# Two-layer trunk of gated matrix-memory and linear-recurrent blocks with RMS norms

A Trainium2 kernel in Tile, and a series of changes to it. Each change is traced through the code, then its result is given.

The host lays the weights out as units of two halves; each unit is loaded by DMA, and each half is split into high and low F32R parts H and L by ScalarE and VectorE three halves ahead and consumed by TensorE matmuls, mostly into "acc" tiles in PSUM. When a chunk's last half is done, its post function evacuates the accumulator and usually appends a generator with the remaining vector, scalar and transpose work to the queue `bg`. After each half `pump` adds credit and advances only `bg[0]`; a numeric yield is charged against the credit and a `yield None` ends that pump. `require` runs the queue until a named key is set. Most intermediate tiles share single-slot tags such as "sA" to "sF" of the pool `work`, so the order in which the code first writes them decides which tile waits for which.

## The inputs

The reference program's inputs, by name, type and shape:

~~~text
x: float32 [1, 256, 2048]
norm_g: float32 [2, 2048]
w_in: float32 [2, 2048, 12304]
i_bias: float32 [2, 8]
f_bias: float32 [2, 8]
qk_conv: float32 [2, 4, 2048]
head_norm_g: float32 [2, 2048]
lru_conv_w: float32 [2, 4, 2048]
lru_conv_b: float32 [2, 2048]
w_a: float32 [2, 8, 256, 256]
b_a: float32 [2, 2048]
w_x: float32 [2, 8, 256, 256]
b_x: float32 [2, 2048]
lam: float32 [2, 2048]
w_out: float32 [2, 4096, 2048]
final_g: float32 [2048]
~~~

## The kernel

This version passes the check below.

~~~python
from collections import deque
from contextlib import ExitStack
import concourse.bass as bass
import concourse.tile as tile
from concourse import mybir
from concourse.masks import make_identity
from concourse._compat import with_exitstack
F32 = mybir.dt.float32
F32R = mybir.dt.float32r
AF = mybir.ActivationFunctionType
ALU = mybir.AluOpType
AX = mybir.AxisListType
PSUM = bass.MemoryType.PSUM
P = 128
D = 2048
T = 256
KT = D // P
DEPTH = 2
NH = 8
NG = 4
EPS = 1e-6
DK_SCALE = 128.0 ** -0.5
C_QK, C_V, C_O, C_Z, C_XB, C_ZB = 0, 2048, 4096, 6144, 8208, 10256
O_NG, O_HG, O_QKW, O_LW, O_LB, O_BA, O_BX, O_LAM, NPAR = 0, 16, 32, 96, 160, 176, 192, 208, 224
AHEAD = 3
def _plan():
    plan = []
    for l in range(DEPTH):
        for g in range(NG):
            fill = [("out", l, g - 1, c) for c in range(4)] if g > 0 else []
            late = [("in", l, "zb", 0)]
            plan += [("in", l, "o", g)] + (late if g == 1 else []) + [("in", l, "v", g), ("in", l, "qk", g)]
            plan += fill[0:1] + [("in", l, "xb", g)] + fill[1:2] + [("in", l, "z", g), ("gate", l, g)]
            if g > 0:
                plan += fill[2:3] + [("in", l, "zb", g)] + fill[3:4]
        if l + 1 < DEPTH:
            plan += [("out", l, NG - 1, c) for c in range(4)]
        else:
            plan.append(("last", l, NG - 1))
    return plan
@with_exitstack
def tile_trunk(ctx, tc, x, xt, par, gw, gb, ws, final_g, out):
    nc = tc.nc
    V, S, G, PE = nc.vector, nc.scalar, nc.gpsimd, nc.tensor
    const = ctx.enter_context(tc.tile_pool(name="const", bufs=1))
    wraw = ctx.enter_context(tc.tile_pool(name="wraw", bufs=3))
    wsp = ctx.enter_context(tc.tile_pool(name="wsp", bufs=4))
    act = ctx.enter_context(tc.tile_pool(name="act", bufs=1))
    work = ctx.enter_context(tc.tile_pool(name="work", bufs=1))
    small = ctx.enter_context(tc.tile_pool(name="small", bufs=2))
    dram = ctx.enter_context(tc.tile_pool(name="dram", bufs=1, space=bass.MemoryType.DRAM))
    ps_main = ctx.enter_context(tc.tile_pool(name="ps_main", bufs=2, space=PSUM))
    ps_aux = ctx.enter_context(tc.tile_pool(name="ps_aux", bufs=4, space=PSUM))
    def aux(name):
        return ps_aux.tile([P, 512], F32, tag="aux", name=name)
    warm = const.tile([P, 1], F32, name="warm")
    V.memset(warm, 0.0)
    S.copy(out=warm, in_=warm)
    x_acc = act.tile([P, 2, D], F32, tag="xacc", name="x_acc")
    xT_parts = []
    xtv = xt.rearrange("(k p) t -> p k t", p=P)
    xv = x.rearrange("(tt p) c -> p tt c", p=P)
    pars = const.tile([P, DEPTH, NPAR], F32, name="pars")
    S.dma_start(out=pars[:, 0, 0:16], in_=par[:, 0:16])
    S.dma_start(out=pars[:, 0, 16:NPAR], in_=par[:, 16:NPAR])
    S.dma_start(out=pars[:, 1, :], in_=par[:, NPAR : 2 * NPAR])
    XTAGS = ("sA", "sC", "sD", "sE")
    def load_xt(c, b):
        if b == 0:
            xT_parts.append(work.tile([P, 4, T], F32, tag=XTAGS[c], name=f"xp{c}"))
        k = 4 * c + 2 * b
        nc.sync.dma_start(out=xT_parts[c][:, 2 * b : 2 * b + 2, :], in_=xtv[:, k : k + 2, :])
    def load_x(c):
        if c == 0:
            nc.sync.dma_start(out=gbs, in_=gb.rearrange("h (l c) -> h l c", l=DEPTH))
            for l in range(DEPTH):
                nc.sync.dma_start(out=gwr[l], in_=gw[l])
            new_ss()
        cs = slice(512 * c, 512 * c + 512)
        nc.sync.dma_start(out=x_acc[:, :, cs], in_=xv[:, :, cs])
        square_sum(c)
        if c == 3:
            st["x_in"] = True
    gbs = const.tile([NH, DEPTH, 2], F32, name="gbs")
    gwr = [small.tile([P, KT, 16], F32, tag="gwr", name=f"gwr{l}") for l in range(DEPTH)]
    ident = const.tile([P, P], F32, name="ident")
    make_identity(nc, ident)
    ones = const.tile([P, P], F32, name="ones")
    G.memset(ones, 1.0)
    epst = const.tile([P, 1], F32, name="epst")
    G.memset(epst, EPS)
    gwp = const.tile([P, KT, 104], F32R, name="gwp")
    G.memset(gwp.bitcast(F32), 0.0)
    def tt_(o, a, b, op):
        return V.tensor_tensor(out=o, in0=a, in1=b, op=op)
    def stt(o, a, s, b, op0, op1):
        return V.scalar_tensor_tensor(out=o, in0=a, scalar=s, in1=b, op0=op0, op1=op1)
    def ts_(o, a, s1, op0, s2=None, op1=None):
        if s2 is None:
            return V.tensor_scalar(out=o, in0=a, scalar1=s1, scalar2=None, op0=op0)
        return V.tensor_scalar(out=o, in0=a, scalar1=s1, scalar2=s2, op0=op0, op1=op1)
    def log1p_exp_half(x_, tl):
        z = tl("z")
        stt(z, x_, -1.0, x_, ALU.mult, ALU.min)
        S.activation(out=z, in_=z, func=AF.Exp)
        d = tl("d")
        ts_(d, z, 2.0, ALU.add)
        V.reciprocal(out=d, in_=d)
        s = tl("s")
        tt_(s, z, d, ALU.mult)
        s2 = z
        tt_(s2, s, s, ALU.mult)
        p = d
        ts_(p, s2, 1.0 / 15, ALU.mult)
        for c in (13, 11, 9, 7, 5, 3):
            stt(p, p, 1.0 / c, s2, ALU.add, ALU.mult)
        stt(p, p, 1.0, s, ALU.add, ALU.mult)
        return p
    sp4 = const.tile([P, DEPTH, 16], F32, name="sp4")
    sp8 = const.tile([P, DEPTH, 16], F32, name="sp8")
    lam = pars[:, :, O_LAM : O_LAM + 16]
    def tl_lam(nm):
        return small.tile([P, DEPTH, 16], F32, tag=f"lam_{nm}", name=f"lam_{nm}", bufs=1)
    def lam_gen():
        ql = log1p_exp_half(lam, tl_lam)
        nl = tl_lam("n")
        ts_(nl, lam, -4.0, ALU.mult, 0.0, ALU.max)
        stt(sp4, ql, 8.0, nl, ALU.mult, ALU.add)
        ts_(sp8, sp4, -2.0, ALU.mult)
        yield 1.5
    def order(ins, prev):
        tc.add_manual_dep(ins.ins, prev.ins.name,
                          mybir.DependencyInfo(mybir.DependencyClass.NoSync, mybir.DependencyReason.DATA),
                          reason="one table load for each group of functions")
    bg = deque()
    def pump(budget):
        st["credit"] = min(st["credit"] + budget, budget)
        while bg and st["credit"] > 0:
            try:
                c = next(bg[0])
            except StopIteration:
                bg.popleft()
                continue
            if c is None:
                break
            st["credit"] -= c
    def require(key):
        while key not in st:
            try:
                next(bg[0])
            except StopIteration:
                bg.popleft()
    def drain():
        while bg:
            for _ in bg.popleft():
                pass
    halves = []
    st = {"nload": 0, "credit": 0.0}
    def load_unit(n):
        raw = wraw.tile([P, 2048], F32, tag="raw", name="raw")
        u = st["nload"]
        st["nload"] += 1
        if n < 4:
            w = 512 if n == 0 else 1024
            for o in range(0, 2048, w):
                if o % 1024 == 0:
                    load_xt(n, o // 1024)
                nc.sync.dma_start(out=raw[:, o : o + w], in_=ws[u][:, o : o + w])
        else:
            nc.sync.dma_start(out=raw, in_=ws[u])
        return raw
    def add_unit(mms, before=None, after=None):
        box = {}
        for i in range(2):
            halves.append(dict(box=box, i=i, mm=mms[i], split=None,
                               before=before if i == 0 else None, after=after if i == 1 else None))
    def prepare(hf):
        n = len(xT_parts) if hf["i"] == 0 else 1
        if hf["i"] == 0:
            hf["box"]["raw"] = load_unit(n)
            if n < 4:
                split_xT(0, n, xT_parts[n], range(4 * n, 4 * n + 4))
            if 4 <= st["nload"] < 8:
                load_x(st["nload"] - 4)
        r = hf["box"]["raw"][:, 1024 * hf["i"] : 1024 * hf["i"] + 1024]
        H = wsp.tile([P, 1024], F32R, tag="H", name="wH")
        L = wsp.tile([P, 1024], F32R, tag="L", name="wL")
        w = 1024 if n else 512
        for o in range(0, 1024, w):
            S.copy(out=H[:, o : o + w], in_=r[:, o : o + w])
            tt_(L[:, o : o + w], r[:, o : o + w], H.bitcast(F32)[:, o : o + w], ALU.subtract)
        hf["split"] = (H, L)
    def mm_a(acc, aH, aL, k0, first, last):
        def f(H, L):
            Hv = H.rearrange("p (k c) -> p k c", k=2)
            Lv = L.rearrange("p (k c) -> p k c", k=2)
            a_H, a_L, ps = aH(), aL(), acc()
            for k in range(2):
                kt = k0 + k
                for t in range(2):
                    tsl = slice(P * t, P * t + P)
                    s = first and k == 0
                    e = last and k == 1
                    PE.matmul(ps[:, t, :], a_H[:, kt, tsl], Hv[:, k, :], start=s, stop=False)
                    PE.matmul(ps[:, t, :], a_H[:, kt, tsl], Lv[:, k, :], start=False, stop=False)
                    PE.matmul(ps[:, t, :], a_L[:, kt, tsl], Hv[:, k, :], start=False, stop=e)
        return f
    def mm_b(acc, k0, first, last):
        def f(H, L):
            Hv = H.rearrange("p (k c) -> p k c", k=4)
            Lv = L.rearrange("p (k c) -> p k c", k=4)
            ps = acc()
            xs = st["x"]
            for k in range(4):
                kt = k0 + k
                for ct in range(2):
                    csl = slice(P * ct, P * ct + P)
                    s = first and k == 0
                    e = last and k == 3
                    PE.matmul(ps[:, ct, :], Hv[:, k, csl], xs[:, kt].rearrange("p a t -> p (a t)"),
                              start=s, stop=False, skip_group_check=True)
                    PE.matmul(ps[:, ct, T : 2 * T], Lv[:, k, csl], xs[:, kt, 0, :], start=False, stop=e,
                              skip_group_check=True)
        return f
    def chunk_in(l, kind, g, postfn, beforefn=None):
        def make_acc():
            box = {}
            def acc():
                if "t" not in box:
                    box["t"] = ps_main.tile([P, 2, 512], F32, tag="acc", name="acc")
                return box["t"]
            return acc
        if kind in ("qk", "xb", "zb"):
            for s_ in range(2):
                acc = make_acc()
                for u in range(2):
                    mms = [mm_b(acc, 8 * u + 4 * i, u == 0 and i == 0, u == 1 and i == 1) for i in range(2)]
                    add_unit(mms, after=(lambda acc=acc, s_=s_: postfn(acc(), s_)) if u == 1 else None)
        else:
            acc = make_acc()
            for u in range(4):
                mms = [mm_a(acc, lambda: st["x"][:, :, 0], lambda: st["x"][:, :, 1], 4 * u + 2 * i,
                            u == 0 and i == 0, u == 3 and i == 1) for i in range(2)]
                add_unit(mms, before=beforefn if u == 0 else None,
                         after=(lambda: postfn(acc())) if u == 3 else None)
    def bc(ap2, n):
        return ap2.unsqueeze(1).to_broadcast([P, n, T])
    def rms_stats(l):
        ss = st["ss"]
        ms = small.tile([P, 2], F32, tag="ms", name="ms")
        V.tensor_reduce(out=ms, in_=ss, axis=AX.X, op=ALU.add)
        rstd = small.tile([P, 2], F32, tag="rstd", name="rstd")
        S.activation(out=rstd, in_=ms, func=AF.Sqrt, bias=epst, scale=1.0 / D)
        V.reciprocal(out=rstd, in_=rstd)
        st["rstd", l] = rstd
    def rms_bcast(l):
        rstd = st["rstd", l]
        dg = work.tile([P, 2, P], F32, tag="sF", name="dg")
        for t in range(2):
            ts_(dg[:, t, :], ident, rstd[:, t : t + 1], ALU.mult)
        ps = aux("ps_rb")
        PE.matmul(ps[:, 0:T], ones, dg.rearrange("p t c -> p (t c)"), start=True, stop=True)
        rb = small.tile([P, T], F32, tag="rb", name="rb", bufs=1)
        V.tensor_copy(out=rb, in_=ps[:, 0:T])
        st["rb", l] = rb
    def new_ss():
        st["ss"] = small.tile([P, 2, 4], F32, tag="ss", name="ss", bufs=1)
    def square_sum(c):
        for t in range(2):
            junk = work.tile([P, 512], F32, tag="sF", name="junk")
            S.activation(out=junk, in_=x_acc[:, t, 512 * c : 512 * c + 512], func=AF.Square,
                         accum_out=st["ss"][:, t, c : c + 1])
    def conv(padt, o, ct, wcol, l, bias, oc=None):
        oc = ct if oc is None else oc
        wv = pars[:, l, wcol : wcol + 4]
        if bias is None:
            S.activation(out=o[:, oc, :], in_=padt[:, ct, 0:T], func=AF.Copy, scale=wv[:, 0:1])
        else:
            S.activation(out=o[:, oc, :], in_=padt[:, ct, 0:T], func=AF.Identity, scale=wv[:, 0:1], bias=bias)
        for j in range(1, 4):
            stt(o[:, oc, :], padt[:, ct, j : j + T], wv[:, j : j + 1], o[:, oc, :], ALU.mult, ALU.add)
    def evac_b(l, o, acc):
        require(("rb", l))
        S.copy(out=o, in_=acc[:, :, 0:T])
        tt_(o, o, acc[:, :, T : 2 * T], ALU.add)
        tt_(o, o, bc(st["rb", l], 2), ALU.mult)
        st["credit"] -= 1.2
    def evac_pad(l, acc):
        padt = work.tile([P, 2, 260], F32, tag="pad", name="padt", bufs=2)
        G.memset(padt[:, :, 0:3], 0.0)
        evac_b(l, padt[:, :, 3 : 3 + T], acc)
        return padt
    nG_d = [dram.tile([NH, T], F32, name=f"nG_d{l}") for l in range(DEPTH)]
    def gates(l):
        gr = gwr[l]
        for s in range(2):
            hs, ls = slice(32 * s, 32 * s + 8), slice(64 + 32 * s, 72 + 32 * s)
            S.copy(out=gwp[:, :, hs], in_=gr[:, :, 8 * s : 8 * s + 8])
            tt_(gwp[:, :, ls], gr[:, :, 8 * s : 8 * s + 8], gwp.bitcast(F32)[:, :, hs], ALU.subtract)
    def gates_mm(l):
        ps = aux("ps_g")
        o = ps[0:104, 0:T]
        for kt in range(KT):
            PE.matmul(o, gwp[:, kt, :], st["x"][:, kt, 0, :], start=kt == 0, stop=False)
            PE.matmul(o, gwp[:, kt, :], st["x"][:, kt, 1, :], start=False, stop=kt == KT - 1)
        st["ps_g"] = ps
    def gates_gen(l):
        ps, rb = st["ps_g"], st["rb", l]
        def sc(nm):
            return small.tile([NH, T], F32, tag=f"sc_{nm}", name=f"sc_{nm}", bufs=1)
        gi, x_ = sc("i"), sc("f")
        t_ = sc("z")
        tt_(x_, ps[32:40, 0:T], rb[32:40, :], ALU.mult)
        tt_(t_, ps[96:104, 0:T], rb[96:104, :], ALU.mult)
        stt(x_, x_, gbs[:, l, 1:2], t_, ALU.add, ALU.add)
        t_ = sc("s")
        tt_(gi, ps[0:8, 0:T], rb[0:8, :], ALU.mult)
        tt_(t_, ps[64:72, 0:T], rb[64:72, :], ALU.mult)
        tt_(gi, gi, t_, ALU.add)
        yield 0.6
        q = log1p_exp_half(x_, sc)
        yield 4
        ts_(q, q, -2.0, ALU.mult)
        stt(x_, x_, 0.0, q, ALU.min, ALU.add)
        Fc = sc("z")
        V.tensor_tensor_scan(out=Fc, data0=ones[0:NH, 0:1].to_broadcast([NH, T]), data1=x_, initial=0.0, op0=ALU.mult, op1=ALU.add)
        sT = small.tile([64, T], F32, tag="sT", name="sT", bufs=1)
        G.memset(sT, 0.0)
        stt(sT[0:8, :], gi, gbs[:, l, 0:1], Fc, ALU.add, ALU.subtract)
        Gm = sc("s")
        V.tensor_tensor_scan(out=Gm, data0=sT[0:8, :], data1=sT[0:8, :], initial=0.0, op0=ALU.max, op1=ALU.max)
        stt(sT[32:40, :], Fc, -1.0, Gm, ALU.mult, ALU.subtract)
        nG = sc("d")
        ts_(nG, Gm, -1.0, ALU.mult)
        nc.gpsimd.dma_start(out=nG_d[l], in_=nG)
        st["sT"] = sT
        yield 3
    def gates_tr(l):
        sT = st["sT"]
        yield None
        yield None
        pt = aux("ps_sT")
        for t in range(2):
            PE.transpose(out=pt[:, 64 * t : 64 * t + 64], in_=sT[:, P * t : P * t + P], identity=ident[0:64, 0:64])
        ptv = pt[:, 0:128].rearrange("p (t c) -> p t c", t=2)
        aT = small.tile([P, 2, NH], F32, tag="aT", name="aT", bufs=1)
        em = small.tile([P, 2, NH], F32, tag="em", name="em", bufs=1)
        V.tensor_copy(out=aT, in_=ptv[:, :, 0:8])
        S.activation(out=em, in_=ptv[:, :, 32:40], func=AF.Exp)
        st["aT", l], st["em", l] = aT, em
        yield 0.3
    def e_gen(l, g):
        nb = small.tile([P, 2, T], F32, tag="nb", name="nb", bufs=1)
        src = nG_d[l][2 * g : 2 * g + 2, :].rearrange("h t -> (h t)").partition_broadcast(P)
        nc.gpsimd.dma_start(out=nb.rearrange("p h t -> p (h t)"), in_=src)
        yield None
        yield None
        E = small.tile([P, 2, 384], F32, tag="E", name="E", bufs=1)
        aT = st["aT", l]
        for h in range(2):
            hd = 2 * g + h
            ts_(E[:, h, 0:256], nb[:, h, :], aT[:, 0, hd : hd + 1], ALU.add, 0.0, ALU.min)
            ts_(E[:, h, 256:384], nb[:, h, 128:256], aT[:, 1, hd : hd + 1], ALU.add, 0.0, ALU.min)
        yield 0.7
        S.activation(out=E, in_=E, func=AF.Exp)
        for h in range(2):
            for o in (0, 256):
                G.affine_select(out=E[:, h, o : o + 128], in_=E[:, h, o : o + 128], pattern=[[1, 128]],
                                compare_op=ALU.is_ge, fill=0.0, base=0, channel_multiplier=-1)
        st["E", l, g] = E
        yield 0.1
    def mm3(o, aH, aL, bH, bL, first=True, last=True):
        PE.matmul(o, aH, bH, start=first, stop=False)
        PE.matmul(o, aH, bL, start=False, stop=False)
        PE.matmul(o, aL, bH, start=False, stop=last)
    def o_post(l, g, acc):
        if g > 0:
            require(("lru", l, g - 1))
        so = work.tile([P, 2, 512], F32, tag="sA", name="so")
        require(("rstd", l))
        rstd = st["rstd", l]
        for t in range(2):
            S.activation(out=so[:, t, :], in_=acc[:, t, :], func=AF.Sigmoid, scale=rstd[:, t : t + 1])
        st["so", l, g] = so
    def v_post(l, g, acc):
        vH = work.tile([P, 2, 2, 258], F32R, tag="sB", name="vH")
        vL = work.tile([P, 2, 2, 258], F32R, tag="sF", name="vL")
        require(("rstd", l))
        rstd = st["rstd", l]
        G.memset(vH.bitcast(F32)[:, :, :, 256:258], 1.0)
        G.memset(vL.bitcast(F32)[:, :, :, 256:258], 0.0)
        for t in range(2):
            av = acc[:, t, :].rearrange("p (h c) -> p h c", h=2)
            S.activation(out=vH[:, t, :, 0:256], in_=av, func=AF.Copy, scale=rstd[:, t : t + 1])
            stt(vL[:, t, :, 0:256], av, rstd[:, t : t + 1], vH.bitcast(F32)[:, t, :, 0:256], ALU.mult, ALU.subtract)
        st["v", l, g] = (vH, vL)
        bg.append(e_gen(l, g))
    def qk_post(l, g, acc, h):
        padt = evac_pad(l, acc)
        def gen():
            qc = work.tile([P, 2, T], F32, tag="c4", name="qc", bufs=2)
            sg = work.tile([P, 2, T], F32, tag="sC", name="qsg")
            for ct in range(2):
                conv(padt, qc, ct, O_QKW + 4 * (8 * ct + 2 * g + h), l, None)
                yield 1.2
            S.activation(out=sg, in_=qc, func=AF.Sigmoid)
            tt_(qc, qc, sg, ALU.mult)
            yield 0.6
            q = work.tile([P, 2, 2, T], F32R, tag="xcs", name="qks")
            S.copy(out=q[:, :, 0, :], in_=qc)
            tt_(q[:, :, 1, :], qc, q.bitcast(F32)[:, :, 0, :], ALU.subtract)
            yield 0.6
            yield None
            yield None
            yield None
            yield None
            E, em, so, (vH, vL) = st["E", l, g], st["em", l], st["so", l, g], st["v", l, g]
            ps = aux("ps_S")
            for o_, ss_, ts__ in ((0, slice(0, 128), slice(0, 256)), (256, slice(128, 256), slice(128, 256))):
                mm3(ps[:, o_ : o_ + ts__.stop - ts__.start], q[:, 1, 0, ss_], q[:, 1, 1, ss_],
                    q[:, 0, 0, ts__], q[:, 0, 1, ts__])
            Pt = work.tile([P, 384], F32, tag="Pt", name="Pt")
            stt(Pt, ps[:, 0:384], DK_SCALE, E[:, h, :], ALU.mult, ALU.mult)
            PH = work.tile([P, 384], F32R, tag="sD", name="PH")
            PL = work.tile([P, 384], F32R, tag="sC", name="PL")
            S.copy(out=PH, in_=Pt)
            tt_(PL, Pt, PH.bitcast(F32), ALU.subtract)
            yield 1.0
            yield None
            yield None
            yield None
            if h == 0:
                st["hh", l, g] = work.tile([P, 2, 2, 256], F32, tag="sE", name="hh")
                st["mv", l, g] = small.tile([P, 2, 2, 2], F32, tag="mv", name="mv", bufs=1)
            hh, mv = st["hh", l, g], st["mv", l, g]
            for t in range(2):
                pn = aux("ps_n")
                o = pn[:, 0:258]
                a = slice(P * t, P * t + P)
                mm3(o, PH[:, a], PL[:, a], vH[:, 0, h, :], vL[:, 0, h, :], last=t == 0)
                if t == 1:
                    mm3(o, PH[:, 256:384], PL[:, 256:384], vH[:, 1, h, :], vL[:, 1, h, :], first=False)
                dn = small.tile([P, 1], F32, tag="dn", name="dn")
                stt(dn, pn[:, 256:257], -1.0, em[:, t, 2 * g + h : 2 * g + h + 1], ALU.mult, ALU.max)
                tt_(dn, dn, pn[:, 256:257], ALU.max)
                V.reciprocal(out=dn, in_=dn)
                stt(hh[:, t, h, :], pn[:, 0:256], dn, so[:, t, 256 * h : 256 * h + 256], ALU.mult, ALU.mult)
                bs = small.tile([P, 6], F32, tag="bs", name="bs")
                V.bn_stats(out=bs, in_=hh[:, t, h, :])
                V.bn_aggr(out=mv[:, t, h, :], in_=bs)
                yield 1.1
            if h == 0:
                return
            sd = small.tile([P, 2, 2], F32, tag="sd", name="sd", bufs=1)
            S.activation(out=sd, in_=mv[:, :, :, 1], func=AF.Sqrt, bias=epst)
            V.reciprocal(out=sd, in_=sd)
            for hd in range(2):
                for t in range(2):
                    ts_(hh[:, t, hd, :], hh[:, t, hd, :], mv[:, t, hd, 0:1], ALU.subtract, sd[:, t, hd : hd + 1],
                        ALU.mult)
            st["hn", l, g] = hh
            yield 1.0
        bg.append(gen())
    def z_post(l, g, acc):
        require(("hn", l, g))
        require(("rstd", l))
        rstd = st["rstd", l]
        sz = work.tile([P, 2, 512], F32, tag="sC", name="sz")
        za = work.tile([P, 2, 512], F32, tag="sD", name="za")
        for t in range(2):
            S.activation(out=sz[:, t, :], in_=acc[:, t, :], func=AF.Sigmoid, scale=rstd[:, t : t + 1])
            stt(za[:, t, :], acc[:, t, :], rstd[:, t : t + 1], sz[:, t, :], ALU.mult, ALU.mult)
        yH = act.tile([P, 4, T], F32R, tag="yaH", name="yaH", bufs=2)
        yL = act.tile([P, 4, T], F32R, tag="yaL", name="yaL", bufs=2)
        st["ya", l, g] = (yH, yL)
        def gen():
            hh = st["hn", l, g]
            hf = hh.rearrange("p t h c -> p t (h c)")
            tt_(hf, hf, za, ALU.mult)
            yield 1.1
            yield None
            yield None
            yield None
            for b in range(2):
                pt = aux("ps_ty")
                for c in range(2):
                    ct = 2 * b + c
                    for t in range(2):
                        PE.transpose(out=pt[:, 256 * c + P * t : 256 * c + P * t + P],
                                     in_=hf[:, t, P * ct : P * ct + P], identity=ident)
                for c in range(2):
                    ct = 2 * b + c
                    hg = pars[:, l, O_HG + 4 * g + ct : O_HG + 4 * g + ct + 1]
                    src = pt[:, 256 * c : 256 * c + 256]
                    S.activation(out=yH[:, ct, :], in_=src, func=AF.Copy, scale=hg)
                    stt(yL[:, ct, :], src, hg, yH.bitcast(F32)[:, ct, :], ALU.mult, ALU.subtract)
                yield 0.8
            st["yT", l, g] = True
        bg.append(gen())
    def xb_post(l, g, acc, s_):
        padt = evac_pad(l, acc)
        def gen():
            if s_ == 0:
                st["xcf", l, g] = work.tile([P, 4, T], F32, tag="c4", name="xc", bufs=2)
                st["xcs", l, g] = work.tile([P, 4, 2, T], F32R, tag="xcs", name="xcs")
            xc, xs = st["xcf", l, g], st["xcs", l, g]
            for ct in range(2):
                tix = 4 * g + 2 * s_ + ct
                conv(padt, xc, ct, O_LW + 4 * tix, l, pars[:, l, O_LB + tix : O_LB + tix + 1], oc=2 * s_ + ct)
                yield 1.2
            sl_ = slice(2 * s_, 2 * s_ + 2)
            S.copy(out=xs[:, sl_, 0, :], in_=xc[:, sl_, :])
            tt_(xs[:, sl_, 1, :], xc[:, sl_, :], xs.bitcast(F32)[:, sl_, 0, :], ALU.subtract)
            if s_ == 1:
                st["xc", l, g] = (xc, xs)
            yield 0.6
        bg.append(gen())
    def gate_half(l, g, which):
        def f(H, L):
            xc, xs = st["xc", l, g]
            Hv = H.rearrange("p (b c) -> p b c", b=4)
            Lv = L.rearrange("p (b c) -> p b c", b=4)
            o_t = work.tile([P, 4, T], F32, tag="sA" if which == 0 else "sB", name=f"gate{which}")
            for b in range(2):
                for j in range(2):
                    ps = aux("ps_gt")
                    jl = slice(P * j, P * j + P)
                    for i in range(2):
                        ib = 2 * b + i
                        PE.matmul(ps, Hv[:, ib, jl], xs[:, ib].rearrange("p a t -> p (a t)"), start=i == 0,
                                  stop=False, skip_group_check=True)
                        PE.matmul(ps[:, T : 2 * T], Lv[:, ib, jl], xs[:, ib, 0, :], start=False, stop=i == 1,
                                  skip_group_check=True)
                    ct = 2 * b + j
                    off = (O_BA if which == 0 else O_BX) + 4 * g + ct
                    S.activation(out=o_t[:, ct, :], in_=ps[:, T : 2 * T], func=AF.Identity,
                                 bias=pars[:, l, off : off + 1])
                    tt_(o_t[:, ct, :], o_t[:, ct, :], ps[:, 0:T], ALU.add)
            st["sig"] = S.activation(out=o_t, in_=o_t, func=AF.Sigmoid)
            st["gate", which] = o_t
        return f
    def gate_post(l, g):
        def gen():
            xc, _ = st["xc", l, g]
            r, ig = st["gate", 0], st["gate", 1]
            Dt = work.tile([P, 4, T], F32, tag="sC", name="Dt")
            for ct in range(4):
                tix = 4 * g + ct
                e = S.activation(out=Dt[:, ct, :], in_=r[:, ct, :], func=AF.Exp, scale=sp8[:, l, tix : tix + 1])
                order(e, st["sig"])
                if ct % 2:
                    yield 0.7
            for ct in range(4):
                tix = 4 * g + ct
                S.activation(out=r[:, ct, :], in_=r[:, ct, :], func=AF.Tanh, scale=sp4[:, l, tix : tix + 1])
                if ct % 2:
                    yield 0.7
            a = work.tile([P, 4, T], F32, tag="sD", name="a")
            yield 0
            tt_(ig, ig, xc, ALU.mult)
            yield 1.1
            ts_(Dt, Dt, 0.5, ALU.mult, 0.5, ALU.add)
            yield 0.6
            stt(a, r, 1.0, Dt, ALU.add, ALU.mult)
            yield 1.1
            stt(Dt, a, 2.0, Dt, ALU.subtract, ALU.mult)
            yield 1.1
            S.activation(out=r, in_=r, func=AF.Sqrt, scale=4.0)
            ts_(a, Dt, -2.0, ALU.mult, -1.0, ALU.add)
            yield 0.6
            stt(ig, ig, -1.0, Dt, ALU.mult, ALU.mult)
            yield 1.1
            tt_(ig, ig, r, ALU.mult)
            yield 1.1
            for ct in range(4):
                V.tensor_tensor_scan(out=xc[:, ct, :], data0=a[:, ct, :], data1=ig[:, ct, :], initial=0.0,
                                     op0=ALU.mult, op1=ALU.add)
                yield 0.6
            st["lru", l, g] = True
        bg.append(gen())
    def zb_post(l, g, acc, s_):
        if s_ == 0:
            require(("yT", l, g))
            st["zb", l, g] = work.tile([P, 4, T], F32, tag="sE", name="zb")
            yH = act.tile([P, 4, T], F32R, tag="ybH", name="ybH", bufs=2)
            yL = act.tile([P, 4, T], F32R, tag="ybL", name="ybL", bufs=2)
            st["yb", l, g] = (yH, yL)
        zb = st["zb", l, g]
        yH, yL = st["yb", l, g]
        sl_ = slice(2 * s_, 2 * s_ + 2)
        evac_b(l, zb[:, sl_, :], acc)
        def gen():
            xc, _ = st["xc", l, g]
            sg = work.tile([P, 2, T], F32, tag="sF", name="zsg")
            S.activation(out=sg, in_=zb[:, sl_, :], func=AF.Sigmoid)
            tt_(sg, zb[:, sl_, :], sg, ALU.mult)
            yield 0.6
            tt_(zb[:, sl_, :], sg, xc[:, sl_, :], ALU.mult)
            yield 0.6
            S.copy(out=yH[:, sl_, :], in_=zb[:, sl_, :])
            tt_(yL[:, sl_, :], zb[:, sl_, :], yH.bitcast(F32)[:, sl_, :], ALU.subtract)
            if s_ == 1:
                st["ybT", l, g] = True
            yield 0.6
        bg.append(gen())
    def split_xT(l, c, src, kts):
        for j, kt in enumerate(kts):
            ng = pars[:, l, O_NG + kt : O_NG + kt + 1]
            xn = st["x_n"]
            S.activation(out=xn[:, kt, 0, :], in_=src[:, j, :], func=AF.Copy, scale=ng)
            stt(xn[:, kt, 1, :], src[:, j, :], ng, xn.bitcast(F32)[:, kt, 0, :], ALU.mult, ALU.subtract)
    def new_xT():
        st["x_n"] = act.tile([P, KT, 2, T], F32R, tag="x", name="x_s")
    def out_chunk(l, g, c):
        box = {}
        def acc():
            if "t" not in box:
                box["t"] = ps_main.tile([P, 2, 512], F32, tag="acc", name="acc")
            return box["t"]
        cs = slice(512 * c, 512 * c + 512)
        def postfn():
            ps = acc()
            if g == NG - 1 and c == 0:
                new_ss()
                new_xT()
            xs = x_acc[:, :, cs]
            tt_(xs, xs, ps, ALU.add)
            st["credit"] -= 1.1
            if g < NG - 1:
                return
            def gen():
                square_sum(c)
                yield None
                for b in range(2):
                    pt = aux("ps_tx")
                    for j in range(2):
                        for t in range(2):
                            PE.transpose(out=pt[:, 256 * j + P * t : 256 * j + P * t + P],
                                         in_=x_acc[:, t, 512 * c + 256 * b + P * j : 512 * c + 256 * b + P * j + P],
                                         identity=ident)
                    split_xT(l + 1, c, pt.rearrange("p (j t) -> p j t", j=2), (4 * c + 2 * b, 4 * c + 2 * b + 1))
                    yield 0.8
            bg.append(gen())
        for half_src in range(2):
            key = ("ya", l, g) if half_src == 0 else ("yb", l, g)
            mms = [mm_a(acc, (lambda k=key: st[k][0]), (lambda k=key: st[k][1]), 2 * i,
                        half_src == 0 and i == 0, half_src == 1 and i == 1) for i in range(2)]
            ready = ("ybT" if half_src else "yT", l, g)
            add_unit(mms, before=lambda k=ready: require(k), after=postfn if half_src == 1 else None)
    def layer_start(l):
        def first_before():
            drain()
            if l > 0:
                st["x"] = st["x_n"]
        return first_before
    def emit_in(l, kind, g):
        def first_gen(acc):
            while "x_in" not in st:
                yield None
            gates(l)
            rms_stats(l)
            o_post(l, g, acc)
            yield None
            yield None
            rms_bcast(l)
            yield None
            gates_mm(l)
            yield None
            yield from gates_gen(l)
            if l == 0:
                yield from lam_gen()
            yield from gates_tr(l)
        posts = {"o": o_post, "v": v_post, "qk": qk_post, "xb": xb_post, "z": z_post, "zb": zb_post}
        if kind == "o" and g == 0:
            chunk_in(l, kind, g, lambda a: bg.append(first_gen(a)), layer_start(l))
        else:
            chunk_in(l, kind, g, lambda a, *s_: posts[kind](l, g, a, *s_))
    def last_out(l, g):
        ov = out.rearrange("(tt p) c -> p tt c", p=P)
        accs = {}
        kept = []
        fg = []
        def load_fg():
            for i, tag in enumerate(("sA", "sC")):
                t_ = work.tile([P, 1024], F32, tag=tag, name=f"fg{i}")
                G.dma_start(out=t_, in_=final_g[1024 * i : 1024 * i + 1024].partition_broadcast(P))
                fg.append(t_)
        def acc(c, t):
            if (c, t) not in accs:
                if c < 2:
                    a = ps_main.tile([P, 2, 512], F32, tag="acc", name="acc")
                    accs[c, 0], accs[c, 1] = a[:, 0, :], a[:, 1, :]
                else:
                    accs[c, t] = aux("acc_x")
            return accs[c, t]
        def mms(kp, c, t, H, L):
            Hv = H.rearrange("p (k c) -> p k c", k=2)
            Lv = L.rearrange("p (k c) -> p k c", k=2)
            yH, yL = st["ya" if kp < 2 else "yb", l, g]
            o = acc(c, t)
            tsl = slice(P * t, P * t + P)
            for k in range(2):
                kt = 2 * (kp % 2) + k
                PE.matmul(o, yH[:, kt, tsl], Hv[:, k, :], start=kp == 0 and k == 0, stop=False)
                PE.matmul(o, yH[:, kt, tsl], Lv[:, k, :], start=False, stop=False)
                PE.matmul(o, yL[:, kt, tsl], Hv[:, k, :], start=False, stop=kp == 3 and k == 1)
        def add_in(c, t):
            xs = x_acc[:, t, 512 * c : 512 * c + 512]
            tt_(xs, xs, acc(c, t), ALU.add)
            junk = work.tile([P, 512], F32, tag="sF", name="junk")
            S.activation(out=junk, in_=xs, func=AF.Square, accum_out=st["ss"][:, t, c : c + 1])
            if c < 3:
                G.tensor_tensor(out=xs, in0=xs, in1=fg[c // 2][:, 512 * (c % 2) : 512 * (c % 2) + 512], op=ALU.mult)
        def finish(t):
            ms = small.tile([P, 1], F32, tag="ms", name="ms")
            V.tensor_reduce(out=ms, in_=st["ss"][:, t, :], axis=AX.X, op=ALU.add)
            rs = small.tile([P, 1], F32, tag="rs", name="rs")
            S.activation(out=rs, in_=ms, func=AF.Sqrt, bias=epst, scale=1.0 / D)
            V.reciprocal(out=rs, in_=rs)
            xs = x_acc[:, t, 1536:2048]
            stt(xs, xs, rs, fg[1][:, 512:1024], ALU.mult, ALU.mult)
            for c in range(3):
                xs = x_acc[:, t, 512 * c : 512 * c + 512]
                if c < 2:
                    S.activation(out=xs, in_=xs, func=AF.Copy, scale=rs)
                else:
                    ts_(xs, xs, rs, ALU.mult)
            for c in (3, 0, 2, 1):
                cs = slice(512 * c, 512 * c + 512)
                nc.sync.dma_start(out=ov[:, t, cs], in_=x_acc[:, t, cs])
        def half_fn(kp, c):
            def f(H, L):
                if kp == 0 and c == 0:
                    new_ss()
                    load_fg()
                require(("yT" if kp < 2 else "ybT", l, g))
                if kp < 3:
                    for t in range(2):
                        mms(kp, c, t, H, L)
                    return
                kept.append((H, L))
                mms(3, c, 0, H, L)
                add_in(c, 0)
                if c == 3:
                    mms(3, 0, 1, *kept[0])
                    finish(0)
                    add_in(0, 1)
                    for c_ in range(1, 4):
                        mms(3, c_, 1, *kept[c_])
                        add_in(c_, 1)
                    finish(1)
            return f
        for kp in range(4):
            for c in (0, 2):
                add_unit([half_fn(kp, c), half_fn(kp, c + 1)])
    new_xT()
    st["x"] = st["x_n"]
    for item in _plan():
        if item[0] == "in":
            emit_in(*item[1:])
        elif item[0] == "gate":
            _, l, g = item
            add_unit([gate_half(l, g, 0), gate_half(l, g, 1)],
                     before=lambda l=l, g=g: require(("xc", l, g)), after=lambda l=l, g=g: gate_post(l, g))
        elif item[0] == "out":
            out_chunk(*item[1:])
        else:
            last_out(*item[1:])
    nprep = 0
    for n, hf in enumerate(halves):
        while nprep < len(halves) and nprep <= n + AHEAD:
            prepare(halves[nprep])
            nprep += 1
        if hf["before"]:
            hf["before"]()
        hf["mm"](*hf["split"])
        hf["split"] = None
        if hf["after"]:
            hf["after"]()
        pump(1.05 if len(bg) <= 2 else 2.6)
    drain()
def _units():
    sl = lambda a, n: slice(a, a + n)
    units = []
    def chunk(l, kind, g):
        if kind in ("qk", "xb", "zb"):
            for s in range(2):
                if kind == "qk":
                    cs = [sl(256 * g + 128 * s, 128), sl(1024 + 256 * g + 128 * s, 128)]
                else:
                    cs = [sl((C_XB if kind == "xb" else C_ZB) + 512 * g + 256 * s, 256)]
                for u in range(2):
                    units.append([("w_in", l, (sl(1024 * u + 512 * i, 512), cs)) for i in range(2)])
        else:
            cs = [sl({"v": C_V, "o": C_O, "z": C_Z}[kind] + 512 * g, 512)]
            for u in range(4):
                units.append([("w_in", l, (sl(512 * u + 256 * i, 256), cs)) for i in range(2)])
    def out(l, g, c):
        for src in range(2):
            units.append([("w_out", l, (sl(2048 * src + 512 * g + 256 * i, 256), [sl(512 * c, 512)]))
                          for i in range(2)])
    for item in _plan():
        if item[0] == "in":
            chunk(*item[1:])
        elif item[0] == "gate":
            _, l, g = item
            units.append([(w, l, sl(2 * g, 2)) for w in ("w_a", "w_x")])
        elif item[0] == "out":
            out(*item[1:])
        else:
            _, l, g = item
            for kp in range(4):
                rows = sl(2048 * (kp // 2) + 512 * g + 256 * (kp % 2), 256)
                for c in (0, 2):
                    units.append([("w_out", l, (rows, [sl(512 * (c + i), 512)])) for i in range(2)])
    return units
def _layout(i):
    import numpy as np
    f = {k: np.asarray(v) for k, v in i.items()}
    def cols(a):
        return a.reshape(DEPTH, KT, P).transpose(2, 0, 1)
    def taps(a):
        return a.reshape(DEPTH, 4, KT, P).transpose(3, 0, 2, 1).reshape(P, DEPTH, KT * 4)
    par = np.concatenate([cols(f["norm_g"]), cols(f["head_norm_g"]), taps(f["qk_conv"]), taps(f["lru_conv_w"]),
                          cols(f["lru_conv_b"]), cols(f["b_a"]), cols(f["b_x"]), cols(f["lam"])], axis=2)
    x = f["x"].reshape(T, D)
    gw = f["w_in"][:, :, 8192:8208].reshape(DEPTH, KT, P, 16).transpose(0, 2, 1, 3)
    gb = np.stack([f["i_bias"], f["f_bias"]], axis=-1).transpose(1, 0, 2).reshape(NH, DEPTH * 2)
    units = _units()
    ws = np.empty((len(units), P, 2, 1024), np.float32)
    for n, u in enumerate(units):
        for i, (name, l, blocks) in enumerate(u):
            w = f[name][l]
            if name in ("w_a", "w_x"):
                piece = w[blocks].reshape(4, P, 256)
            else:
                rows, cols_ = blocks
                piece = np.concatenate([w[rows, c] for c in cols_], axis=1)
                piece = piece.reshape(-1, P, piece.shape[1])
            ws[n, :, i] = piece.transpose(1, 0, 2).reshape(P, 1024)
    return {"x": x, "xt": x.T, "par": par.reshape(P, DEPTH * NPAR), "gw": gw, "gb": gb,
            "ws": ws.reshape(len(units), P, 2048), "final_g": f["final_g"]}
def kernel(**inputs):
    import numpy as _np
    import concourse.bacc as _bacc
    import concourse.tile as _tile
    from concourse import mybir as _mybir
    from concourse.bass_utils import run_bass_kernel_spmd as _run
    nc = _bacc.Bacc("TRN2", target_bir_lowering=False, num_devices=1)
    arrays, args = {}, []
    for name, a in _layout(inputs).items():
        a = _np.ascontiguousarray(a)
        arrays[f"in_{name}_dram"] = a
        args.append(nc.dram_tensor(f"in_{name}_dram", a.shape, _mybir.dt.from_np(a.dtype), kind="ExternalInput").ap())
    args.append(nc.dram_tensor("out_0_dram", (T, D), _mybir.dt.from_np(_np.dtype("float32")), kind="ExternalOutput").ap())
    with _tile.TileContext(nc) as tc:
        tile_trunk(tc, *args)
    r = _run(nc, [arrays], core_ids=[0])
    return r.results[0]["out_0_dram"].reshape(1, T, D)
~~~

## The check

Each version is built for the chip and then run in the instruction-level simulator with its race detector on. The run must end, and the outputs must be finite and agree with the reference within bounds. A version can fail by a data race (a PSUM bank conflict among them), a semaphore race, a deadlock, NaN or inf, wrong values, a read of memory that it has not written, or a refusal by the build. The simulator fills memory that was never written with NaN and refuses most reads of bytes that still belong to an earlier tile. Tile gives a tile its slot at its first write; tiles of one tag take their slots in the order in which the code first writes them, while other ready work may be reordered; a deadlock over slots is found when the kernel is built.

## Change 1, to the kernel above

~~~diff
--- before.py
+++ after.py
@@ -339,6 +339,8 @@
         sT = st["sT"]
         yield None
         yield None
+        yield None
+        yield None
         pt = aux("ps_sT")
         for t in range(2):
             PE.transpose(out=pt[:, 64 * t : 64 * t + 64], in_=sT[:, P * t : P * t + P], identity=ident[0:64, 0:64])
@@ -358,11 +360,9 @@
         E = small.tile([P, 2, 384], F32, tag="E", name="E", bufs=1)
         aT = st["aT", l]
         for h in range(2):
-            hd = 2 * g + h
-            ts_(E[:, h, 0:256], nb[:, h, :], aT[:, 0, hd : hd + 1], ALU.add, 0.0, ALU.min)
-            ts_(E[:, h, 256:384], nb[:, h, 128:256], aT[:, 1, hd : hd + 1], ALU.add, 0.0, ALU.min)
-        yield 0.7
-        S.activation(out=E, in_=E, func=AF.Exp)
+            S.activation(out=E[:, h, 0:256], in_=nb[:, h, :], func=AF.Exp, bias=aT[:, 0, 2 * g + h : 2 * g + h + 1])
+            S.activation(out=E[:, h, 256:384], in_=nb[:, h, 128:256], func=AF.Exp,
+                         bias=aT[:, 1, 2 * g + h : 2 * g + h + 1])
         for h in range(2):
             for o in (0, 256):
                 G.affine_select(out=E[:, h, o : o + 128], in_=E[:, h, o : o + 128], pattern=[[1, 128]],
@@ -410,7 +410,6 @@
             S.copy(out=q[:, :, 0, :], in_=qc)
             tt_(q[:, :, 1, :], qc, q.bitcast(F32)[:, :, 0, :], ALU.subtract)
             yield 0.6
-            yield None
             yield None
             yield None
             yield None
@@ -777,7 +776,7 @@
         hf["split"] = None
         if hf["after"]:
             hf["after"]()
-        pump(1.05 if len(bg) <= 2 else 2.6)
+        pump(1.0 if len(bg) <= 1 else 1.9)
     drain()
 def _units():
     sl = lambda a, n: slice(a, a + n)
~~~

The change computes E with Exp biased by aT in place of the add, min and Exp, moves idle yields between gates_tr and qk_post, and changes the pump budgets. Two things are to be checked: whether every entry of E that the removed min could change is replaced by G.affine_select before use, and whether the tiles sharing each work tag are still first written in an order that lets every slot be released.

`Gm` is a running maximum of `sT[0:8, :]` started at 0.0; `nb` carries -Gm and `aT` the same sT values. For a source s at or before t the sum is therefore at most 0 and its Exp at most 1. Columns 128 to 255 pair t = 128..255 with s = 0..127, all s < t. Every s > t entry lies in the 128-column squares of `for o in (0, 256)`, where `G.affine_select` keeps t - s >= 0 and substitutes `fill=0.0` before Pt reads E. Every entry that the removed min could change is replaced; that none of them overflows on these inputs is likely.

Only `bg[0]` is advanced, so generators keep their order under any budget. `require(("hn", l, g))` puts PH and PL of both heads before sz and za, `require(("lru", l, g - 1))` puts the last uses of gate0 and gate1 before so and the next vH, and `require(("yT", l, g))` puts hh's transposes before zb. In "sF", both zsg steps precede the next vL: two zb generators with their `evac_b` charges cost 6.0, against eight pumps of at least 1.0. In these single-slot tags every slot's readers precede its next writer. In "pad" the xb padt can be written ahead of head 1's convs, but those convs need nothing written later, so its slot is released too.

Verdict: it passes the check.

Result: the version passed the check.

## Change 2, to the kernel above

~~~diff
--- before.py
+++ after.py
@@ -339,6 +339,8 @@
         sT = st["sT"]
         yield None
         yield None
+        yield None
+        yield None
         pt = aux("ps_sT")
         for t in range(2):
             PE.transpose(out=pt[:, 64 * t : 64 * t + 64], in_=sT[:, P * t : P * t + P], identity=ident[0:64, 0:64])
@@ -374,8 +376,6 @@
         PE.matmul(o, aH, bL, start=False, stop=False)
         PE.matmul(o, aL, bH, start=False, stop=last)
     def o_post(l, g, acc):
-        if g > 0:
-            require(("lru", l, g - 1))
         so = work.tile([P, 2, 512], F32, tag="sA", name="so")
         require(("rstd", l))
         rstd = st["rstd", l]
@@ -413,7 +413,6 @@
             yield None
             yield None
             yield None
-            yield None
             E, em, so, (vH, vL) = st["E", l, g], st["em", l], st["so", l, g], st["v", l, g]
             ps = aux("ps_S")
             for o_, ss_, ts__ in ((0, slice(0, 128), slice(0, 256)), (256, slice(128, 256), slice(128, 256))):
@@ -462,7 +461,6 @@
             yield 1.0
         bg.append(gen())
     def z_post(l, g, acc):
-        require(("hn", l, g))
         require(("rstd", l))
         rstd = st["rstd", l]
         sz = work.tile([P, 2, 512], F32, tag="sC", name="sz")
@@ -777,7 +775,7 @@
         hf["split"] = None
         if hf["after"]:
             hf["after"]()
-        pump(1.05 if len(bg) <= 2 else 2.6)
+        pump(1.0 if len(bg) <= 1 else 1.9)
     drain()
 def _units():
     sl = lambda a, n: slice(a, a + n)
~~~

The change removes require on "lru" from o_post and on "hn" from z_post, moves idle yields between gates_tr and qk_post, and changes the pump budgets. Two things are to be checked: whether so can get the "sA" slot after gate_post's last use of gate0, and whether both qk_post generators first write PH and PL before z_post first writes za and sz in "sD" and "sC".

Numbering halves from 0, group 0's gate occupies 40 and 41, and `o_post` for g = 1 follows half 49. The Sqrt into `r` and `tt_(ig, ig, r, ALU.mult)` are emitted in later pumps, so the code writes so before gate0's last use. Those uses touch only r, ig, xc, Dt and a. Dt follows sz, already read in `z_post`, and a follows za, read by the generator in front. Nothing there needs so, so this work runs ahead, gate0 is released and so gets "sA".

In layer 0, group 0, `qk_post` runs at halves 19 and 23 and `z_post` at 39. With 1.0 per pump until `v_post` at 15 and 1.9 from there on, `e_gen` ends at 24; head 0 writes PH and PL at 29 and its two 1.1 steps fall at 32. Head 1 runs both convs at 33, silu and split at 34, three None at 35 to 37, and PH and PL at 38. Layer 1, counted from its own first half, skips the wait for "x_in" and `lam_gen` and reaches this at 36. For g > 0, counting the first qk half as 0, it is half 19 against 31 for `z_post`. Both heads precede za and sz everywhere.

Verdict: it passes the check.

Result: the version passed the check.

## Change 3, on top of change 1

~~~diff
--- before.py
+++ after.py
@@ -374,8 +374,6 @@
         PE.matmul(o, aH, bL, start=False, stop=False)
         PE.matmul(o, aL, bH, start=False, stop=last)
     def o_post(l, g, acc):
-        if g > 0:
-            require(("lru", l, g - 1))
         so = work.tile([P, 2, 512], F32, tag="sA", name="so")
         require(("rstd", l))
         rstd = st["rstd", l]
@@ -461,7 +459,6 @@
             yield 1.0
         bg.append(gen())
     def z_post(l, g, acc):
-        require(("hn", l, g))
         require(("rstd", l))
         rstd = st["rstd", l]
         sz = work.tile([P, 2, 512], F32, tag="sC", name="sz")
@@ -575,11 +572,9 @@
                 V.tensor_tensor_scan(out=xc[:, ct, :], data0=a[:, ct, :], data1=ig[:, ct, :], initial=0.0,
                                      op0=ALU.mult, op1=ALU.add)
                 yield 0.6
-            st["lru", l, g] = True
         bg.append(gen())
     def zb_post(l, g, acc, s_):
         if s_ == 0:
-            require(("yT", l, g))
             st["zb", l, g] = work.tile([P, 4, T], F32, tag="sE", name="zb")
             yH = act.tile([P, 4, T], F32R, tag="ybH", name="ybH", bufs=2)
             yL = act.tile([P, 4, T], F32R, tag="ybL", name="ybL", bufs=2)
@@ -598,8 +593,6 @@
             yield 0.6
             S.copy(out=yH[:, sl_, :], in_=zb[:, sl_, :])
             tt_(yL[:, sl_, :], zb[:, sl_, :], yH.bitcast(F32)[:, sl_, :], ALU.subtract)
-            if s_ == 1:
-                st["ybT", l, g] = True
             yield 0.6
         bg.append(gen())
     def split_xT(l, c, src, kts):
@@ -644,8 +637,7 @@
             key = ("ya", l, g) if half_src == 0 else ("yb", l, g)
             mms = [mm_a(acc, (lambda k=key: st[k][0]), (lambda k=key: st[k][1]), 2 * i,
                         half_src == 0 and i == 0, half_src == 1 and i == 1) for i in range(2)]
-            ready = ("ybT" if half_src else "yT", l, g)
-            add_unit(mms, before=lambda k=ready: require(k), after=postfn if half_src == 1 else None)
+            add_unit(mms, after=postfn if half_src == 1 else None)
     def layer_start(l):
         def first_before():
             drain()
@@ -732,7 +724,6 @@
                 if kp == 0 and c == 0:
                     new_ss()
                     load_fg()
-                require(("yT" if kp < 2 else "ybT", l, g))
                 if kp < 3:
                     for t in range(2):
                         mms(kp, c, t, H, L)
@@ -776,7 +767,7 @@
         hf["split"] = None
         if hf["after"]:
             hf["after"]()
-        pump(1.0 if len(bg) <= 1 else 1.9)
+        pump(1.3)
     drain()
 def _units():
     sl = lambda a, n: slice(a, a + n)
~~~

The change removes the require calls on "lru", "hn", "yT" and "ybT" with two of those flags, "lru" and "ybT", and gives pump a flat budget of 1.3. Two things are to be checked: whether yH and yL are written in program order before the matmuls of out_chunk and half_fn read them, and whether PH of both heads is first written before za takes "sD".

At the first gate half G, `require(("xc", l, g))` clears the queue ahead of `z_post`'s generator, whose 1.1, three None and two 0.8 end by G+4. Then come `gate_post`'s 11.9 and two zb generators; the last yL write is reached after 14.9. The tightest reader, `out_chunk` for g = 3 of layer 0, reads that part at G+21: sixteen pumps give 20.8, less 0.3 owed and 4.6 charged by posts, 15.9. `half_fn` reads yb from G+26. These writes come first.

Numbering halves from 0, layer 0's group 0 calls `z_post` at 39. With 1.3 per pump, head 0's PH is written at 32 and its two 1.1 steps fall at 35. Head 1's convs fall at 36 and 37 and its silu at 38, and three `yield None` still precede PH. So za takes the one "sD" slot first. Head 1's PH waits for za's release; that needs `tt_(hf, hf, za, ALU.mult)`; that needs hh normalized by head 1; that needs `pn`, a product of PH. The circle closes on one slot, and the build deadlocks.

Verdict: it deadlocks.

Result: the version deadlocked.

~~~text
DeadlockException: Deadlock detected!
Tile padt_2264 (needed by I-2265, InstMemset from kernel.py::290) is waiting for a slot of tag 'pad' of pool 'work' (bufs=2); all of that tag's slots are held by padt_1942, padt_2047.
Tile PH_1203 (needed by I-1205, InstTensorCopy from kernel.py::423) is waiting for a slot of tag 'sD' of pool 'work' (bufs=1); all of that tag's slots are held by za_1183.
Tile nb_4894 (needed by I-4895, InstDMACopy from kernel.py::357) is waiting for a slot of tag 'nb' (without tag= or offset=, a tile's tag is its name) of pool 'small' (bufs=1); all of that tag's slots are held by nb_3370.
Tile E_3415 (needed by I-3416, InstActivation from kernel.py::363) is waiting for a slot of tag 'E' (without tag= or offset=, a tile's tag is its name) of pool 'small' (bufs=1); all of that tag's slots are held by E_1891.
[cut]
~~~

## Change 4, on top of change 2

~~~diff
--- before.py
+++ after.py
@@ -376,6 +376,8 @@
         PE.matmul(o, aH, bL, start=False, stop=False)
         PE.matmul(o, aL, bH, start=False, stop=last)
     def o_post(l, g, acc):
+        if g > 0:
+            require(("lru", l, g - 1))
         so = work.tile([P, 2, 512], F32, tag="sA", name="so")
         require(("rstd", l))
         rstd = st["rstd", l]
@@ -461,6 +463,7 @@
             yield 1.0
         bg.append(gen())
     def z_post(l, g, acc):
+        require(("hn", l, g))
         require(("rstd", l))
         rstd = st["rstd", l]
         sz = work.tile([P, 2, 512], F32, tag="sC", name="sz")
~~~

The change puts back require on "lru" in o_post for g > 0 and require on "hn" in z_post. Two things are to be checked: whether a generator in bg sets each key before bg runs empty, and whether the work that require runs early first writes its tiles in "sA", "sC" and "sD" in an order that lets each slot be released.

`require` pops finished generators and would index an empty `bg` if nobody set its key. `st["hn", l, g]` is set by the h = 1 generator, which `qk_post` appends before the xb and z chunks. `st["lru", l, g]` is set by `gate_post`'s generator, appended after half 41 for group 0, while `o_post` for g = 1 follows half 49. Keys stay in `st` once set, and `if g > 0` keeps `first_gen`, itself running as `bg[0]`, from asking for "lru". Each key is set before the queue empties.

The forced steps are the same generators in the same queue order. In "sD" the code writes PH of head 0, PH of head 1, za, then a; in "sC" qsg and PL of each head, sz, then Dt. PH and PL are read by `mm3` before "hn" is set, sz by `z_post` itself, and za by the z generator queued before `gate_post`'s. In "sA", `tt_(ig, ig, r, ALU.mult)` is emitted before "lru" is set, hence before so. Each slot's last reader precedes the next first write, so all are released.

Verdict: it passes the check.

Result: the version passed the check.

## Change 5, on top of change 2

~~~diff
--- before.py
+++ after.py
@@ -477,8 +477,6 @@
             tt_(hf, hf, za, ALU.mult)
             yield 1.1
             yield None
-            yield None
-            yield None
             for b in range(2):
                 pt = aux("ps_ty")
                 for c in range(2):
@@ -493,7 +491,6 @@
                     S.activation(out=yH[:, ct, :], in_=src, func=AF.Copy, scale=hg)
                     stt(yL[:, ct, :], src, hg, yH.bitcast(F32)[:, ct, :], ALU.mult, ALU.subtract)
                 yield 0.8
-            st["yT", l, g] = True
         bg.append(gen())
     def xb_post(l, g, acc, s_):
         padt = evac_pad(l, acc)
@@ -574,11 +571,9 @@
                 V.tensor_tensor_scan(out=xc[:, ct, :], data0=a[:, ct, :], data1=ig[:, ct, :], initial=0.0,
                                      op0=ALU.mult, op1=ALU.add)
                 yield 0.6
-            st["lru", l, g] = True
         bg.append(gen())
     def zb_post(l, g, acc, s_):
         if s_ == 0:
-            require(("yT", l, g))
             st["zb", l, g] = work.tile([P, 4, T], F32, tag="sE", name="zb")
             yH = act.tile([P, 4, T], F32R, tag="ybH", name="ybH", bufs=2)
             yL = act.tile([P, 4, T], F32R, tag="ybL", name="ybL", bufs=2)
@@ -597,8 +592,6 @@
             yield 0.6
             S.copy(out=yH[:, sl_, :], in_=zb[:, sl_, :])
             tt_(yL[:, sl_, :], zb[:, sl_, :], yH.bitcast(F32)[:, sl_, :], ALU.subtract)
-            if s_ == 1:
-                st["ybT", l, g] = True
             yield 0.6
         bg.append(gen())
     def split_xT(l, c, src, kts):
@@ -643,8 +636,7 @@
             key = ("ya", l, g) if half_src == 0 else ("yb", l, g)
             mms = [mm_a(acc, (lambda k=key: st[k][0]), (lambda k=key: st[k][1]), 2 * i,
                         half_src == 0 and i == 0, half_src == 1 and i == 1) for i in range(2)]
-            ready = ("ybT" if half_src else "yT", l, g)
-            add_unit(mms, before=lambda k=ready: require(k), after=postfn if half_src == 1 else None)
+            add_unit(mms, after=postfn if half_src == 1 else None)
     def layer_start(l):
         def first_before():
             drain()
@@ -731,7 +723,6 @@
                 if kp == 0 and c == 0:
                     new_ss()
                     load_fg()
-                require(("yT" if kp < 2 else "ybT", l, g))
                 if kp < 3:
                     for t in range(2):
                         mms(kp, c, t, H, L)
@@ -775,7 +766,7 @@
         hf["split"] = None
         if hf["after"]:
             hf["after"]()
-        pump(1.0 if len(bg) <= 1 else 1.9)
+        pump(1.3)
     drain()
 def _units():
     sl = lambda a, n: slice(a, a + n)
~~~

The change removes the require calls on "yT" and "ybT" and the flags "yT", "ybT" and "lru", drops two idle yields in z_post's generator, and gives pump a flat budget of 1.3. Two things are to be checked: whether PH and PL of both heads are first written before z_post writes za and sz, and whether out_chunk and half_fn read yH and yL only after their writes in program order.

Numbering halves from 0, layer 0's group 0 calls `z_post` at half 39. Each pump adds 1.3 and a None ends it. `e_gen` charges 0.7 and 0.1 at half 26, so head 0's convs fall at 26 and 28, silu and split at 29, three None at 30 to 32, PH at 33, and the two 1.1 steps at 36. Head 1 has only its convs, at 37 and 38, when `z_post` writes sz and za.

"sD" has one slot, held now by za. Head 1's PH waits for it. za is freed after `tt_(hf, hf, za, ALU.mult)`, which waits for the hh that head 1 completes; that hh waits for `pn`, and `pn` for PH. No member can move, so the build deadlocks.

With G the first gate half, the z generator writes yH and yL by G+2. The zb generators' last write is reached after 14.9 more; seventeen pumps to G+19 give 22.1 less 4.9, and the earliest reader of yb, `out_chunk` for g = 3, starts at G+20. `half_fn` comes later, so that place holds.

Verdict: it deadlocks.

Result: the version deadlocked.

~~~text
DeadlockException: Deadlock detected!
Tile padt_2266 (needed by I-2267, InstMemset from kernel.py::290) is waiting for a slot of tag 'pad' of pool 'work' (bufs=2); all of that tag's slots are held by padt_1944, padt_2049.
Tile PH_1204 (needed by I-1206, InstTensorCopy from kernel.py::425) is waiting for a slot of tag 'sD' of pool 'work' (bufs=1); all of that tag's slots are held by za_1179.
Tile nb_4897 (needed by I-4898, InstDMACopy from kernel.py::357) is waiting for a slot of tag 'nb' (without tag= or offset=, a tile's tag is its name) of pool 'small' (bufs=1); all of that tag's slots are held by nb_3372.
Tile E_3417 (needed by I-3418, InstTensorScalarPtr from kernel.py::101) is waiting for a slot of tag 'E' (without tag= or offset=, a tile's tag is its name) of pool 'small' (bufs=1); all of that tag's slots are held by E_1892.
[cut]
~~~
